# A change to a kernel

A Trainium2 kernel in raw Bass. Each change is traced through the code before it is run; then its result is given, and at the end why.

## The inputs

From the reference program:

~~~python
D_MODEL = 1024
BATCH = 1
SEQ = 512
DEPTH = 1
N_MEM = 256
D_MIX = D_MODEL
D_A = D_MIX // 4
D_B = D_MIX // 4
D_C = D_MIX // 2
H_A = 4
H_B = 4
H_C = 4
DH_A = D_A // H_A
DH_B = D_B // H_B
DH_C = D_C // H_C
CHUNK = 128
CONV_B = 31
CONV_C = 4
CONV_F = 3
N_XHEADS = 4
DH_X = D_MODEL // N_XHEADS
D_FF = ((8 * D_MODEL // 3 + 255) // 256) * 256
D_IN = 2 * D_A + 2 * D_B + 2 * D_C + 2 * H_C
RMS_EPS = 1e-6
LN_EPS = 1e-5
DEPTH_2 = 2
NSA_HEADS = 8
NSA_KV_GROUPS = 2
NSA_HPG = NSA_HEADS // NSA_KV_GROUPS
NSA_HEAD_DIM = 64
NSA_WIDTH = NSA_HEADS * NSA_HEAD_DIM
NSA_KV_WIDTH = NSA_KV_GROUPS * NSA_HEAD_DIM
NSA_N_KV = 6
CMP_BLOCK = 32
CMP_STRIDE = 16
SEL_BLOCK = 64
SEL_TOP_N = 16
WINDOW = 512
NSA_QBLOCK = 64
POOL_WINDOWS = (2, 4, 8, 16)
POOL_GROUPS = len(POOL_WINDOWS)
POOL_WIDTH = D_MODEL - NSA_WIDTH
POOL_GROUP_DIM = POOL_WIDTH // POOL_GROUPS
A_IN = NSA_WIDTH + NSA_N_KV * NSA_KV_WIDTH + 3 * NSA_HEADS + POOL_WIDTH
GLA_HEADS = 4
GLA_KEY_WIDTH = D_MODEL // 2
def setup_inputs(seed=0):
    out = dict(first_inputs(seed))
    for name, value in second_inputs(seed + 1).items():
        if name != "x":
            out[name + "_2"] = value
    return out
def setup_inputs(seed=0):
    import zlib
    import numpy as np
    out = dict(_drawn_inputs(seed))
    spreads = {}
    factors = {'b_igate': 64.0,
     'ln_a_g': 8.0,
     'ln_a_b': 8.0,
     'conv_b_b': 4.263,
     'gn_b_g': 8.0,
     'gn_b_b': 8.0,
     'conv_c_b': 3.972,
     'hn_c_g': 7.498,
     'skip_c': 8.0,
     'norm_x_g': 8.0,
     'norm_mem_g': 8.0,
     'norm_ffn_g': 4.052,
     'conv_f_b': 5.231,
     'a_cmp_pos_2': 7.066,
     'a_cmp_b1_2': 39.956,
     'c_gate_b_2': 5.258}
    for name, (base, spread) in spreads.items():
        noise = np.random.default_rng([zlib.crc32(name.encode()), seed]).standard_normal(out[name].shape)
        drawn = base * np.exp(spread * noise) if base else spread * noise
        out[name] = __import__('jax').numpy.asarray(drawn.astype(out[name].dtype))
    for name, factor in factors.items():
        out[name] = (out[name] * factor).astype(out[name].dtype)
    return out
~~~

## The kernel

This version passes the check below. Parts that the changes do not touch are left out, as marked.

~~~python
from contextlib import ExitStack
import numpy as np
import concourse.bass as bass
from concourse import mybir
F32 = mybir.dt.float32
F32R = mybir.dt.float32r
BF16 = mybir.dt.bfloat16
ACT = mybir.ActivationFunctionType
ALU = mybir.AluOpType
AX = mybir.AxisListType
P = 128
D = 1024
S = 512
MEM = 256
KC = D // P
# ... lines 16 to 18 left out
HID = 4096
GROUPS = HID // P // KC
CONV_B, CONV_C, CONV_F = 31, 4, 3
RING = 4
# ... lines 23 to 32 left out
START, END = {}, {}
_at = 0
for _name, _n in STAGES:
    START[_name], END[_name] = _at, _at + _n
    _at += _n
N_TILES = _at
NORMS = ["mix", "mem", "xat", "ffn", "fin", "ln1a", "ln2a", "ln1b"]
LAYER_NORMS = NORMS[5:8]
KEPT = ["ln1a", "ln2a", "ln1b"]
LATE = ["xat", "ffn", "fin"]
BEFORE_STAGE = {"mix": "mix_in", "xat": "xq", "ffn": "glu0", "fin": "nsa_in", "ln1a": "mlp_a", "ln2a": "gla_in",
                "ln1b": "mlp_b"}
HALF = KC // 2
# ... lines 46 to 68 left out
    at, out = 0, {}
# ... lines 70 to 80 left out
def weight_stream(i):
# ... lines 82 to 84 left out
    def add(w, cols, k0=0, kc=KC):
# ... lines 86 to 98 left out
    first = len(tiles)
# ... lines 100 to 104 left out
    for at, tile in zip(K_TILE + V_TILE, memory):
# ... lines 106 to 145 left out
    for at in (0, 32, 64):
# ... lines 147 to 166 left out
    for name, (at, n) in where.items():
# ... lines 168 to 218 left out
    for at in (0, 32, 64):
# ... lines 220 to 226 left out
def memory_map(nc):
    m = {}
    at = 16512
    def place(name, shape, dtype, offset):
        m[name] = nc.alloc_sbuf_tensor_at(name, [P] + shape, dtype, offset=offset, align_bytes=4)[:]
    def region(nbytes):
        nonlocal at
        start = at
        at += nbytes
        return start
# ... lines 237 to 247 left out
    place("x_hi", [KC, S], F32R, x)
    place("x_lo", [KC, S], F32R, x + 4 * KC * S)
    y = region(8 * KC * S)
    place("y_hi", [KC, S], F32R, y)
    place("y_lo", [KC, S], F32R, y + 4 * KC * S)
    place("z", [RING, S], F32, region(4 * RING * S))
    place("const", [columns(CONSTS)[1]], F32, region(4 * columns(CONSTS)[1]))
    place("par", [columns(PARAMS)[1]], F32, region(4 * columns(PARAMS)[1] + 140))
    place("alpha_b", [32], F32, region(4 * 32))
    place("alpha_g", [KC], F32, region(4 * KC))
# ... lines 258 to 263 stand in the diff
    arena = fill(at, [("sq", [2, S]), ("xt", [2, S]), ("r_late", [S]), ("mean", [S])])
    place("sum_hl", [2, S], F32R, arena - 4 * 4 * S)
    end = nc.sbuf_usable_end
    a = fill(arena, [("mem_k", [KC, MEM]), ("mem_v", [2, D])])
    place("mem_in", [KC, MEM], F32, arena)
# ... lines 269 to 317 left out
class Program:
# ... lines 319 to 321 left out
        self.acc = ctx.enter_context(nc.psum_tensor("acc", [P, RING, 512], F32))[:]
        self.misc = ctx.enter_context(nc.psum_tensor("misc", [P, 4, 512], F32))[:]
        self.sems = {}
        self.tables = [(self.m["const"], columns(CONSTS)[0]), (self.m["par"], columns(PARAMS)[0]),
                       (self.m["small1"], columns(SMALL1)[0]), (self.m["small2"], columns(SMALL2)[0])]
# ... lines 327 to 333 stand in the diff
    def values_bank(self, quarter):
        return (self.acc[:, 1], self.acc[:, 1], self.acc[:, 0], self.misc[:, 0])[quarter]
    def sem(self, name):
        if name not in self.sems:
            self.sems[name] = self.ctx.enter_context(self.nc.semaphore(name))
        return self.sems[name]
    def view(self, name):
        for tensor, where in self.tables:
            if name in where:
                at, n = where[name]
                return tensor[:, at:at + n]
        raise KeyError(name)
    def col(self, name, c, rows=P):
        return self.view(name)[0:rows, c:c + 1]
class Parts:
    def __init__(self, first, n, rest):
        self.first, self.n, self.rest = first, n, rest
# ... lines 351 to 355 left out
class Own:
    def __init__(self, engine, sem, base=0):
        self.engine, self.sem, self.base, self.n = engine, sem, base, 0
    def mark(self, instruction):
        instruction.then_inc(self.sem, 1)
        self.n += 1
        return self.n
    def settle(self, n=None):
        self.engine.wait_ge(self.sem, self.base + (self.n if n is None else n))
    def link(self, instruction):
        self.mark(instruction)
        self.settle()
def blk(b, n=P):
    return slice(b * n, (b + 1) * n)
def bf(ap):
    return ap.bitcast(F32)
def tensor_program(pr, pe):
    nc, m, acc, misc, sem = pr.nc, pr.m, pr.acc, pr.misc, pr.sem
    mm, turn = nc.tensor.matmul, nc.tensor.transpose
    ident, ones = pr.view("ident"), pr.view("ones")
    x_hi, x_lo, y_hi, y_lo = m["x_hi"], m["x_lo"], m["y_hi"], m["y_lo"]
    def claim(t):
        pe.wait_ge(sem("weights_split"), t + 1)
        if not isinstance(t, int) or t >= RING:
            pe.wait_ge(sem("tile_out"), t - RING + 1)
    def dense(t, slot, hi, lo, kc=KC, after=None):
        claim(t)
        out = acc[:, slot]
        for k in range(kc):
            mm(out, m["w_hi"][:, slot, k], hi[:, k], start=k == 0, stop=False)
            mm(out, m["w_hi"][:, slot, k], lo[:, k], start=False, stop=False)
            last = mm(out, m["w_lo"][:, slot, k], hi[:, k], start=False, stop=k == kc - 1)
            if k == kc - 1:
# ... lines 389 to 394 stand in the diff
            pe.wait_ge(sem("norm_kept"), KC * (KEPT.index(norm) + 1))
    def opening_of(t0, first_tile, hi, lo, high, ready, before, kc=KC, also=None, ready_before=None):
        slots = [(first_tile + j) % RING for j in range(3)]
        for j in range(3):
            claim(t0 + j)
        for k in range(kc):
            if also:
                also(k)
            pe.wait_ge(sem(high), before + k + 1)
# ... lines 404 to 407 left out
            for slot in slots:
                last = mm(acc[:, slot], m["w_hi"][:, slot, k], lo[:, k], start=False, stop=k == kc - 1)
                if k == kc - 1:
                    last.then_inc(sem("tile_done"), 1)
    def pair_opening(t0, hi, lo, high, ready, before, alone, free, also=None):
        slots = [(t0 + j) % RING for j in range(3)]
        def products(k, which):
            pe.wait_ge(sem(high), before + k + 1)
# ... lines 416 to 419 left out
            for slot in which:
                last = mm(acc[:, slot], m["w_hi"][:, slot, k], lo[:, k], start=False, stop=k == KC - 1)
                if k == KC - 1:
                    last.then_inc(sem("tile_done"), 1)
        if free:
            pe.wait_ge(sem("tile_out"), free)
        pe.wait_ge(sem("weights_split"), t0 + 1)
        pe.wait_ge(sem("weights_split"), t0 + 2)
        for k in range(alone):
            products(k, slots[:2])
        pe.wait_ge(sem("weights_split"), t0 + 3)
# ... lines 431 to 436 left out
    def tokens(t0, width, hi, lo, blocks, ready=None, beside=None, banks=None):
        per = TILE // width
        tiles = KC // per
        for j in range(tiles):
            pe.wait_ge(sem("weights_split"), t0 + j + 1)
            w_hi, w_lo = (m[w][:, (t0 + j) % RING].rearrange("p k n -> p (k n)") for w in ("w_hi", "w_lo"))
            for b in range(blocks):
                per_bank = 512 // width
                first, final = b % per_bank == 0, b % per_bank == per_bank - 1
                if banks is None:
                    if j == 0 and first:
                        pe.wait_ge(sem("tile_out"), t0 + b // per_bank - RING + 1)
# ... lines 449 to 459 left out
            last.then_inc(sem("tile_done"), 1)
            if beside:
                beside(j)
    def late_opening(t0, first_tile, norm):
        slots = [(first_tile + j) % RING for j in range(3)]
        before = chunks_before(norm)
        for j in range(3):
            slot = slots[j]
            claim(t0 + j)
            for k in range(KC - 1):
                pe.wait_ge(sem("norm_ready"), before + k + 1)
                mm(acc[:, slot], m["w_hi"][:, slot, k], x_hi[:, k], start=k == 0, stop=False)
                mm(acc[:, slot], m["w_hi"][:, slot, k], x_lo[:, k], start=False, stop=False)
                mm(acc[:, slot], m["w_lo"][:, slot, k], x_hi[:, k], start=False, stop=False)
            if j == 1:
                sum_squares(norm)
        pe.wait_ge(sem("norm_ready"), before + KC)
        for slot in slots:
            mm(acc[:, slot], m["w_hi"][:, slot, KC - 1], x_hi[:, KC - 1], start=False, stop=False)
            mm(acc[:, slot], m["w_hi"][:, slot, KC - 1], x_lo[:, KC - 1], start=False, stop=False)
            mm(acc[:, slot], m["w_lo"][:, slot, KC - 1], x_hi[:, KC - 1], start=False, stop=True).then_inc(sem("tile_done"), 1)
# ... lines 481 to 489 stand in the diff
        pe.wait_ge(sem("norm_added"), chunks_before(name) + KC)
        mm(pr.norm_banks(name, n)[1], ones, m["sum_sq"][:, 0:n], start=True, stop=True).then_inc(sem("norm_summed"), 1)
    def sum_features(name, part):
        i = LAYER_NORMS.index(name)
# ... lines 494 to 496 left out
            return
        first = START[BEFORE_STAGE[name]]
        summed = pr.norm_banks(name)[1]
        for x, (bank, parts) in enumerate(((misc[:, 0, :], "sum_hl"), (summed, "sq_hl"))):
# ... lines 501 to 511 stand in the diff
            mm(acc[:, slot], ones, m["const"][:, 0:S], start=True, stop=True)
    idle_products(1)
    sum_squares("mix")
    idle_products(2)
# ... lines 516 to 519 left out
    pair_opening(0, x_hi, x_lo, "norm_high", "norm_ready", 0, 4, 0, memory_norm)
# ... lines 521 to 527 left out
        last = turn(misc[:, 0, 16 + 4 * sb:20 + 4 * sb], m["row_em"][0:4, blk(sb)], ident[0:4, 0:4])
# ... lines 529 to 535 left out
    def mem_k(c):
        t = START["mem_kv"] + K_TILE[c]
        pe.wait_ge(sem("weights_split"), t + 1)
        pe.wait_ge(sem("tile_out"), START["mem_kv"] + (K_OUT[c - 1] if c else 0))
# ... lines 540 to 543 left out
        last.then_inc(sem("tile_done"), 1)
    def mem_v(j):
        t = START["mem_kv"] + V_TILE[j]
        pe.wait_ge(sem("weights_split"), t + 1)
        if j == 2:
            pe.wait_ge(sem("tile_out"), START["mem_kv"] + V_OUT[0])
        if j == 4:
            pe.wait_ge(sem("tile_out"), START["mem_kv"] + K_OUT[7])
        if j == 6:
            pe.wait_ge(sem("std_scaled"), 1)
        bank = pr.values_bank(j // 2)
        for b in range(MEM // P):
            out = bank[:, blk(b, 256)]
            for i in range(4):
                k = 4 * (j % 2) + i
                w_hi, w_lo = (m[w][:, t % RING].rearrange("p k n -> p (k n)")[:, blk(i, 256)] for w in ("w_hi", "w_lo"))
# ... lines 560 to 562 left out
        last.then_inc(sem("tile_done"), 1)
    def conv_mean(c):
        pe.wait_ge(sem("conv_b"), c + 1)
        mm(misc[:, 2 + c], pr.view("avg64"), m["conv_b"][:, c], start=True, stop=True).then_inc(sem("std_mean"), 1)
    def conv_var(c):
        pe.wait_ge(sem("std_sq"), c + 1)
        mm(misc[:, c], pr.view("avg64"), m["sq"][:, c], start=True, stop=True).then_inc(sem("std_var"), 1)
# ... lines 570 to 620 left out
    pe.wait_ge(sem("tile_out"), START["mem_kv"])
# ... lines 622 to 656 left out
    def xq_tile(c):
        t = xq + c
        slot = t % RING
        out = acc[:, (c + 1) % 2]
        pe.wait_ge(sem("weights_split"), t + 1)
        pe.wait_ge(sem("tile_out"), xq + (0, 1)[c - 3] if c < 5 else t - 1)
# ... lines 663 to 666 left out
        last.then_inc(sem("tile_done"), 1)
    def x_scores(head):
        pe.wait_ge(sem("tile_out"), xq + 2 * head + 2)
# ... lines 670 to 694 left out
                pe.wait_ge(sem("tile_out"), xq + 3)
# ... lines 696 to 724 left out
    def glu_group(g, first=0):
        t0, n, before = START["glu%d" % g], GLU_GROUPS[g], sum(GLU_GROUPS[:g])
# ... lines 727 to 736 left out
    t0 = START["nsa_in"]
    def nsa_tile(j, after=None):
        dense(t0 + j, (t0 + j) % RING, x_hi, x_lo, after=after)
    pe.wait_ge(sem("norm_rstd"), NORMS.index("fin") + 1)
    for tb in range(TB):
        last = turn(misc[:, 3, tb:tb + 1], m["r_late"][0:1, blk(tb)], ident[0:1, 0:1])
# ... lines 743 to 745 left out
    pe.wait_ge(sem("tile_out"), t0 + 3)
# ... lines 747 to 757 left out
        last = turn(misc[:, 2, tb * 32:tb * 32 + 24], m["gate_f"][0:24, blk(tb)], ident[0:24, 0:24])
# ... lines 759 to 766 left out
        last = mm(misc[:, 2, 128 + g * 64:192 + g * 64], m["hid_v"][rows_v, g].rearrange("p c n -> p (c n)"),
                  cmp_w2[rows_v], start=g == 0, stop=g == 1)
# ... lines 769 to 773 left out
            pe.wait_ge(sem("tile_out"), t0 + 7)
# ... lines 775 to 819 left out
        bank = misc[:, 2 + tb % 2]
# ... lines 821 to 837 left out
            pe.wait_ge(sem("tile_out"), t0 + 13)
# ... lines 839 to 851 left out
    pe.wait_ge(sem("tile_out"), END["nsa_in"])
# ... lines 853 to 865 left out
    def nsa_opening():
        first = START["nsa_out"]
# ... lines 868 to 870 left out
        for k in (4, 5, 6, 7, 0, 1, 2, 3):
# ... lines 872 to 882 left out
            for slot in slots:
                last = mm(acc[:, slot], m["w_hi"][:, slot, k], y_lo[:, k], start=False, stop=k == 3)
                if k == 3:
                    last.then_inc(sem("tile_done"), 1)
    def normed_stage(name, norm):
        for c in range(3, KC):
            if c == HALF + 1:
                sum_features(norm, 0)
            dense(START[name] + c, (START[name] + c) % RING, y_hi, y_lo)
# ... lines 892 to 899 stand in the diff
            if next_norm and c == HALF + 1:
                sum_features(next_norm, 0)
            dense(t0 + 8 + c, (START[name] + 8 + c) % RING, y_hi, y_lo)
# ... lines 903 to 909 stand in the diff
    def residual_turned(bank, b, half):
        for i in range(HALF):
            mm(bank[:, blk(i)], m["h"][:, HALF * half + i, blk(b)], ident, start=i == 0, stop=False, is_transpose=True)
    def closing(name, norm, high):
        g = GROUPS - 1
        t0 = START[name] + 16 * g
        opening(t0, START[name], norm)
        for j in range(3, 8):
            dense(t0 + j, (START[name] + j) % RING, x_hi, x_lo)
        pe.wait_ge(sem("tile_out"), t0)
        for b in range(TB):
            residual_turned(misc[:, b], b, 0)
        def products(bank, t, b, j):
            w_hi, w_lo = (m[w][:, t % RING].rearrange("p k n -> p (k n)") for w in ("w_hi", "w_lo"))
# ... lines 924 to 929 left out
        for j in range(4):
            t = t0 + 8 + j
            pe.wait_ge(sem("weights_split"), t + 1)
            pe.wait_ge(sem(high), g * 8 + 2 * j + 2)
            pe.wait_ge(sem("tile_out"), t0 + 2 * j + 2)
# ... lines 935 to 940 left out
            last.then_inc(sem("tile_done"), 1)
        pe.wait_ge(sem("closed_first"), TB)
        pe.sem_inc(sem("tile_done"), 1)
        pe.wait_ge(sem("tile_out"), t0 + 8)
        for b in range(TB):
            residual_turned(acc[:, b], b, 1)
        for b in range(TB):
            for j in range(4):
                pe.wait_ge(sem("weights_split"), t0 + 12 + j + 1)
# ... lines 950 to 956 left out
    pe.wait_ge(sem("tile_out"), START["gla_in"] + 1)
# ... lines 958 to 962 left out
    def r_tile(c, beside=None):
        t = START["gla_in"] + 17 + c
        slot = t % RING
        out = acc[:, 1 - c % 2]
        pe.wait_ge(sem("weights_split"), t + 1)
        pe.wait_ge(sem("tile_out"), START["gla_in"] + (14, 17)[c] if c < 2 else t - 1)
        for k in range(KC):
# ... lines 970 to 972 left out
            if k == KC - 1:
                last.then_inc(sem("tile_done"), 1)
# ... lines 975 to 988 left out
    def gla_updates(head, first, end):
        pe.wait_ge(sem("gla_kd"), head + 1)
        if head or first:
            pe.wait_ge(sem("gla_state"), 7 * head + first)
# ... lines 993 to 1001 left out
        bank = misc[:, 2 + tb // 2] if head == 3 else acc[:, 2 + tb // 2]
# ... lines 1003 to 1027 left out
        bank = misc[:, c // 7]
# ... lines 1029 to 1068 left out
    pe.wait_ge(sem("tile_out"), END["gla_in"] - 1)
# ... lines 1070 to 1073 left out
def scalar_program(pr, act):
    nc, m, acc, misc, sem = pr.nc, pr.m, pr.acc, pr.misc, pr.sem
    f = nc.scalar.activation
    z = m["z"]
    own = Own(act, sem("act_step"))
    def out(t, slot, dst, func=ACT.Copy, src=None, **more):
        act.wait_ge(sem("tile_done"), t + 1)
        f(dst, acc[:, slot] if src is None else src, func, **more).then_inc(sem("tile_out"), 1)
    def out_wide(t, last, dst, func=ACT.Copy, src=None):
        act.wait_ge(sem("tile_done"), last + 1)
        f(dst, acc[:, t % RING] if src is None else src, func).then_inc(sem("tile_out"), 1)
    def rsqrt(dst, src, scale, eps, name):
        own.link(f(dst, src, ACT.Ln, bias=eps, scale=scale))
        f(dst, dst, ACT.Exp, scale=-0.5).then_inc(sem(name), 1)
# ... lines 1088 to 1092 left out
    def high_chunks(name, high, keep, chunks=range(KC + 1)):
        before = chunks_before(name)
# ... lines 1095 to 1103 left out
    def rms_rstd(name, n=S):
        rstd, summed, _ = pr.norm_banks(name, n)
        act.wait_ge(sem("norm_summed"), NORMS.index(name) + 1)
        rsqrt(rstd, summed, 1.0 / D, RMS_EPS, "norm_rstd")
    def rms_high(name, hi, n=S, chunks=range(KC + 1)):
        banks = pr.norm_banks(name, n)[2]
        def high(k):
            f(hi[:, k], banks[k % 3], ACT.Copy).then_inc(sem("norm_high"), 1)
        high_chunks(name, high, None, chunks)
    def residual_rms(name, t0, gain):
        logs()
        for k in range(KC):
            act.wait_ge(sem("tile_out"), t0 + k + 1)
            if k >= 2:
                act.wait_ge(sem("norm_ready"), chunks_before(name) + k - 1)
            own.link(f(pr.late_bank(k), m["h"][:, k], ACT.Copy, scale=pr.col(gain, k)))
            f(m["x_hi"][:, k], pr.late_bank(k), ACT.Copy).then_inc(sem("norm_high"), 1)
            square(name, k, m["h"])
        act.wait_ge(sem("norm_summed"), NORMS.index(name) + 1)
        rsqrt(m["r_late"], pr.norm_banks(name)[1], 1.0 / D, RMS_EPS, "norm_rstd")
# ... lines 1124 to 1132 stand in the diff
                act.wait_ge(sem("ln_sum"), 2 * i + 2)
                f(m["sum_hl"][:, 0], misc[:, 3, :], ACT.Copy).then_inc(sem("ln_high"), 1)
                act.wait_ge(sem("norm_added"), chunks_before(name) + KC - 1)
# ... lines 1136 to 1153 stand in the diff
        square("mix", k, m["h"])
    rms_rstd("mix")
    rms_high("mix", m["x_hi"])
    act.wait_ge(sem("mem_in"), 16)
# ... lines 1158 to 1162 left out
    act.wait_ge(sem("tile_done"), 1)
    own.mark(f(z[0:4, 0], acc[0:4, 0], ACT.Identity, bias=pr.col("b_igate", 0, 4)))
    fr, rt = z[0:4, 1], m["row_t"][0:4]
    out(0, 0, fr, ACT.Identity, src=acc[32:36, 0], bias=pr.col("b_fgate", 0, 4))
# ... lines 1167 to 1169 left out
    act.wait_ge(sem("tile_out"), 1)
    own.link(f(rt, fr, ACT.Abs))
    own.link(f(rt, rt, ACT.Exp, scale=-1.0))
    f(rt, rt, ACT.Ln, bias=1.0).then_inc(sem("row_ln"), 1)
# ... lines 1174 to 1180 left out
    act.wait_ge(sem("tile_out"), 9)
# ... lines 1182 to 1205 left out
    def qkv_out(head):
        for x, dst in enumerate((m["q_c"], m["k_c"])):
            act.wait_ge(sem("qkv"), 3 * head + x + 1)
            f(dst, misc[:, x, :], ACT.Copy, scale=(float(P) ** -0.5, 1.0)[x]).then_inc(sem("qkv_out"), 1)
        act.wait_ge(sem("qkv"), 3 * head + 3)
        f(m["v_c"][:, :, 0:P], acc[:, 2].rearrange("p (b n) -> p b n", b=TB), ACT.Copy).then_inc(sem("qkv_out"), 1)
    def mem_k(c):
        out(START["mem_kv"] + K_TILE[c], 0, m["mem_k"][:, c], src=acc[:, 0, 0:MEM])
    def mem_v(quarter):
        act.wait_ge(sem("tile_done"), START["mem_kv"] + V_TILE[2 * quarter + 1] + 1)
        f(m["mem_v"][:, :, blk(quarter, 256)], pr.values_bank(quarter).rearrange("p (b n) -> p b n", b=2), ACT.Copy)\
            .then_inc(sem("tile_out"), 2)
# ... lines 1218 to 1220 left out
    def cell_gain(head):
        act.wait_ge(sem("cell_turned"), head + 1)
        bank = acc[:, 3]
        f(bank, bank, ACT.Copy, scale=pr.col("hn_c_g", head)).then_inc(sem("cell_gained"), 1)
# ... lines 1225 to 1246 left out
    for c in range(2):
        f(m["ya_hi"][:, c], m["y_mix"][:, c], ACT.Copy).then_inc(sem("y_high"), 1)
# ... lines 1249 to 1257 left out
    act.wait_ge(sem("tile_done"), END["mem_kv"])
    act.wait_ge(sem("y_b"), 2)
    for c in range(2, KC):
        if c >= 4:
            act.wait_ge(sem("cell_y"), c - 3)
        f(m["y_hi"][:, c], m["y_mix"][:, c], ACT.Copy).then_inc(sem("y_high"), 1)
# ... lines 1264 to 1273 left out
    def x_probabilities(head):
# ... lines 1275 to 1277 left out
        for mb in range(2):
            f(m["pt_x"][:, head % 2, mb], misc[:, 2 + mb, :], ACT.Copy).then_inc(sem("xa_pt"), 1)
    def x_high(head):
        for e in range(2):
            c = 2 * head + e
            act.wait_ge(sem("xa_o"), c + 1)
            f(m["y_hi"][:, c], misc[:, e] if head == 3 else acc[:, 2 + e], ACT.Copy).then_inc(sem("xa_high"), 1)
# ... lines 1285 to 1297 left out
    def glu_group(g):
        t0, before = START["glu%d" % g], sum(GLU_GROUPS[:g])
        for j in range(GLU_GROUPS[g]):
# ... lines 1301 to 1303 left out
            act.wait_ge(sem("tile_out"), t)
            f(m["g_act"][:, j % 2], acc[:, gate], ACT.Gelu).then_inc(sem("tile_out"), 1)
            act.wait_ge(sem("glu_product"), before + j + 1)
            f(m["y_hi"][:, j], acc[:, up], ACT.Copy).then_inc(sem("glu_high"), 1)
# ... lines 1308 to 1312 left out
    t0 = START["nsa_in"]
    act.wait_ge(sem("tile_out"), t0 + 1)
# ... lines 1315 to 1318 left out
    f(m["gate_t"], misc[:, 2, 0:P].rearrange("p (b n) -> p b n", b=TB)[:, :, 0:24], ACT.Copy).then_inc(sem("gate_t"), 1)
    act.wait_ge(sem("cmp_zeroed"), 1)
    act.wait_ge(sem("cmp_hidden"), 1)
    bias, rows_k, rows_v = m["cmp_bias"][:, 0:1], blk(0, 64), blk(1, 64)
    own.link(f(bias, misc[:, 0, 2 * N_CMP:2 * N_CMP + 1], ACT.Identity, bias=pr.col("cmp_b1", 0)))
    hidden = misc[:, 0, 0:2 * N_CMP].rearrange("p (g n) -> p g n", g=2)
    f(m["hid_k"][rows_k, :, 0:N_CMP], hidden[rows_k], ACT.Gelu_apprx_tanh, bias=bias[rows_k]).then_inc(sem("cmp_act"), 1)
    f(m["hid_v"][rows_v, :, :, 0:N_CMP], hidden[rows_v].unsqueeze(2).to_broadcast([64, 2, 4, N_CMP]), ACT.Gelu_apprx_tanh,
      bias=bias[rows_v]).then_inc(sem("cmp_act"), 1)
    act.wait_ge(sem("cmp_kv"), 1)
    for g in range(2):
        f(m["kc"][blk(g, 64), g], misc[blk(g, 64), 1, 0:32], ACT.Copy).then_inc(sem("cmp_kv_out"), 1)
# ... lines 1331 to 1338 left out
    def n_exp(b):
# ... lines 1340 to 1344 left out
        for g in range(2):
            for i in range(heads):
                last = f(m["p_n"][:, b % 3, g, i * n:(i + 1) * n], acc[:, b % 2 * 2 + g, i * n:(i + 1) * n], ACT.Exp,
                         bias=m["n_neg"][:, b % 3, g, i:i + 1], accum_out=m["n_sum"][:, b % 3, g, i:i + 1])
# ... lines 1349 to 1356 left out
    act.wait_ge(sem("tile_out"), t0 + 13)
    act.wait_ge(sem("tile_done"), t0 + 15)
    for tb in range(TB):
        last = f(m["v_br"][:, tb],
                 misc[:, 3 * (tb // 2), blk(tb % 2, 256)].rearrange("p (r n) -> p r n", n=64), ACT.Copy,
                 scale=m["r_col"][:, tb:tb + 1])
        if tb % 2:
            last.then_inc(sem("tile_out"), 1)
    act.wait_ge(sem("cmp_turned"), 1)
    f(m["pct"][:, 0:4], misc[:, 1, :].rearrange("p (j n) -> p j n", j=4), ACT.Copy).then_inc(sem("cmp_pt"), 1)
    pool_high(1)
    for b in range(len(BATCHES)):
# ... lines 1369 to 1375 left out
        f(m["pt_n"][:, b % 2, :, 0:n], misc[:, 0:2, 0:n], ACT.Copy).then_inc(sem("n_pt"), 1)
# ... lines 1377 to 1384 left out
    def mlp(name, norm):
        def up(g):
            for j in range(8):
                t, slot = g * 16 + (START[name] + j), (START[name] + j) % RING
                act.wait_ge(sem("tile_done"), t + 1)
# ... lines 1390 to 1393 left out
                f(m["y_hi"][:, j], acc[:, slot], ACT.Copy).then_inc(sem(name + "_high"), 1)
# ... lines 1395 to 1400 left out
    t0 = START["gla_in"]
    act.wait_ge(sem("tile_done"), t0 + 1)
    f(m["a_hl"][0:96], acc[0:96, t0 % RING], ACT.Copy).then_inc(sem("gla_a_high"), 1)
    act.wait_ge(sem("tile_out"), t0 + 1)
# ... lines 1405 to 1408 left out
    gz, gt, gb = m["gz"], m["gt"], m["gb"]
    def gla_gate(head):
        gz, gt, gb = gate_buffers(m, head)
# ... lines 1412 to 1416 left out
        own.link(f(gt, gt, ACT.Exp, scale=-1.0))
        f(gt, gt, ACT.Ln, bias=1.0).then_inc(sem("gla_ln"), 1)
    def gla_exps(head):
        gz, gt, gb = gate_buffers(m, head)
        act.wait_ge(sem("gla_b"), head + 1)
        f(gz, gb, ACT.Exp, scale=1.0 / 16).then_inc(sem("gla_exp"), 1)
        f(gt, gb, ACT.Exp, scale=-1.0 / 16).then_inc(sem("gla_exp"), 1)
    def gla_last(head):
        gz, gt, gb = gate_buffers(m, head)
# ... lines 1426 to 1428 left out
        f(gz, gz, ACT.Exp, scale=1.0 / 16).then_inc(sem("gla_exp"), 1)
    def v_out(part):
        t = t0 + 9 + 4 * part
        for b in range(TB):
            if b < TB - 1:
                act.wait_ge(sem("gla_v"), (TB - 1) * part + b + 1)
                f(m["v_g"][:, b, blk(part, 512)], acc[:, (t + b) % RING], ACT.Copy).then_inc(sem("tile_out"), 1)
# ... lines 1436 to 1458 left out
    def gla_kd(head):
# ... lines 1460 to 1462 left out
        f(m["kd_tok"][:, head % 2], misc[:, 3, :].rearrange("p (b n) -> p b n", b=TB), ACT.Copy).then_inc(sem("gla_kd"), 1)
    def o_bank(head, tb):
        bank = misc[:, 2 + tb // 2] if head == 3 else acc[:, 2 + tb // 2]
# ... lines 1466 to 1495 left out
    def y_high(first, end):
        act.wait_ge(sem("gla_o"), 16)
        for c in range(first, end):
            act.wait_ge(sem("gla_gained"), c + 1)
            f(m["y_hi"][:, c], m["r_g"][c], ACT.Copy).then_inc(sem("gla_high"), 1)
# ... lines 1501 to 1514 left out
def vector_program(pr, dve):
    nc, m, acc, misc, sem = pr.nc, pr.m, pr.acc, pr.misc, pr.sem
    v = nc.vector
    z, h, xt = m["z"], m["h"], m["xt"]
    own = Own(dve, sem("dve_step"))
    def split(src, hi, lo, name, step=own):
        step.link(v.tensor_copy(hi, src))
        v.tensor_tensor(lo, src, bf(hi), ALU.subtract).then_inc(sem(name), 1)
    def add_squares(name, k, n=S):
        if k == 0:
            return
        before = chunks_before(name)
# ... lines 1527 to 1530 left out
        elif before:
            dve.wait_ge(sem("norm_summed"), NORMS.index(name))
        v.tensor_tensor(running if k < KC - 1 else m["sum_sq"][:, 0:n], running, m["sq"][:, k % 2, 0:n], ALU.add)\
            .then_inc(sem("norm_added"), 1 if k > 1 else 2)
    def scaled_chunks(name, scale, low, also=None):
        before = chunks_before(name)
        kept = KC * KEPT.index(name) if name in KEPT else None
        dve.wait_ge(sem("norm_rstd"), NORMS.index(name) + 1)
        for k in range(KC):
            if k >= 3:
                dve.wait_ge(sem("norm_ready"), before + k - 2)
                if kept is not None:
                    dve.wait_ge(sem("norm_kept"), kept + k - 2)
            scale(k).then_inc(sem("norm_scaled"), 1)
# ... lines 1545 to 1551 left out
    def rms(name, src, gain, hi, lo, n=S):
        rstd, _, banks = pr.norm_banks(name, n)
        def scale(k):
# ... lines 1555 to 1558 left out
    def residual_rms(name, add):
        def low(k):
            dve.wait_ge(sem("norm_high"), chunks_before(name) + k + 1)
            v.tensor_tensor(m["x_lo"][:, k], pr.late_bank(k), bf(m["x_hi"][:, k]), ALU.subtract).then_inc(sem("norm_ready"), 1)
# ... lines 1563 to 1566 left out
            if k >= 2:
                add_squares(name, k - 1)
        low(KC - 1)
        add_squares(name, KC - 1)
    def residual_ln(name, t0, add):
# ... lines 1572 to 1577 stand in the diff
                dve.wait_ge(sem("tile_out"), t0 + k + 1)
                if k < HALF - 1:
                    own.link(v.tensor_tensor(part, part, h[:, k], ALU.add))
                else:
                    v.tensor_tensor(total, part, h[:, k], ALU.add).then_inc(sem("ln_sum"), 1)
        dve.wait_ge(sem("ln_mean"), 2 * i + 1)
        for k in range(HALF):
            v.scalar_tensor_tensor(h[:, k], sums, -1.0 / (HALF * P), h[:, k], ALU.mult, ALU.add)\
# ... lines 1586 to 1590 left out
        for k in range(HALF, KC):
            add(k)
            dve.wait_ge(sem("tile_out"), t0 + k + 1)
            if k < KC - 2:
                own.link(v.tensor_tensor(part, part, h[:, k], ALU.add))
            elif k < KC - 1:
                v.tensor_tensor(part, part, h[:, k], ALU.add).then_inc(sem("ln_sum"), 1)
            if k == HALF:
                for early in range(1, HALF):
# ... lines 1600 to 1623 stand in the diff
        scaled_chunks(name, scale, low, next_centre)
    def take(t, slot, c, first=None):
        dve.wait_ge(sem("tile_out"), t)
        dve.wait_ge(sem("tile_done"), t + 1)
        if first is not None:
            own.link(v.tensor_tensor(first, acc[:, slot], h[:, c], ALU.add))
        v.tensor_tensor(h[:, c], acc[:, slot], h[:, c], ALU.add).then_inc(sem("tile_out"), 1)
    def out_late(t, slot, dst, src=None, factor=None):
        dve.wait_ge(sem("tile_out"), t)
        dve.wait_ge(sem("tile_done"), t + 1)
# ... lines 1634 to 1636 left out
            v.tensor_tensor(dst, src, r, ALU.mult).then_inc(sem("tile_out"), 1)
        else:
            v.scalar_tensor_tensor(dst, src, factor, r, ALU.mult, ALU.mult).then_inc(sem("tile_out"), 1)
    def stage_add(name):
        def add(k, first=None):
# ... lines 1642 to 1647 left out
    for j, bias in enumerate(("ln1_b", "ln2_b")):
# ... lines 1649 to 1669 left out
        dve.wait_ge(sem("tile_out"), 3 + 2 * pair)
        before = own.n
# ... lines 1672 to 1686 left out
    for c in range(2):
        dve.wait_ge(sem("tile_out"), 7 + c)
        dve.wait_ge(sem("tile_done"), 8 + c)
        v.tensor_tensor(m["b_in"][:, c, CONV_B - 1:], acc[:, (7 + c) % RING], z[:, 2 + c], ALU.mult)\
            .then_inc(sem("tile_out"), 1)
    dve.wait_ge(sem("rows"), 1)
    v.tensor_tensor(li, row("row_F"), li, ALU.subtract).then_inc(sem("rows"), 1)
# ... lines 1694 to 1696 left out
    v.tensor_tensor(row("row_em"), row("row_F"), row("row_M"), ALU.subtract).then_inc(sem("rows"), 1)
    for head in range(4):
        own.mark(v.scalar_tensor_tensor(ws[:, head], pr.view("causal_T"), -1.0, ws[:, head], ALU.is_ge, ALU.mult))
    dve.wait_ge(sem("tile_out"), 9)
    dve.wait_ge(sem("xconv"), 4)
    before = own.n
# ... lines 1703 to 1714 left out
    dve.wait_ge(sem("tile_out"), 15)
# ... lines 1716 to 1719 left out
        last = v.bn_aggr(m["v_mv"][:, tb], m["v_stats"][:, tb])
# ... lines 1721 to 1732 left out
    before = own.n - TB
# ... lines 1734 to 1738 left out
        last = v.tensor_tensor(vt[:, tb], vt[:, tb], pr.view("ln_a_b"), ALU.add)
# ... lines 1740 to 1747 left out
    def cell_diagonal(head):
        dve.wait_ge(sem("w_off"), 3 * head + 3)
        dve.wait_ge(sem("row_cols_out"), 1)
        for sb in range(TB):
            if head:
                dve.wait_ge(sem("p_c"), 4 * head)
            v.scalar_tensor_tensor(m["w_c"][:, sb, blk(sb)], acc[:, 3, blk(sb)], m["g_col"][:, sb, head:head + 1],
                                   pr.view("causal_T"), ALU.add, ALU.add).then_inc(sem("w_masked"), 1)
    def cell_weights(head):
        for sb, bank, at, counted in ((0, misc[:, 0], 0, 1), (1, misc[:, 1], 0, 2), (3, misc[:, 1], 3 * P, 2),
                                      (2, acc[:, 2], 0, 3)):
# ... lines 1759 to 1795 left out
        bank = acc[:, 3]
# ... lines 1797 to 1800 left out
    dve.wait_ge(sem("tile_out"), START["mem_kv"])
# ... lines 1802 to 1809 left out
    for c in range(2):
        dve.wait_ge(sem("y_high"), c + 1)
        v.tensor_tensor(m["ya_lo"][:, c], m["y_mix"][:, c], bf(m["ya_hi"][:, c]), ALU.subtract).then_inc(sem("y_ready"), 1)
# ... lines 1813 to 1816 left out
    for c in range(2, KC):
        dve.wait_ge(sem("y_high"), c + 1)
        v.tensor_tensor(m["y_lo"][:, c], m["y_mix"][:, c], bf(m["y_hi"][:, c]), ALU.subtract).then_inc(sem("y_ready"), 1)
    residual_rms("xat", stage_add("mix_out"))
    dve.wait_ge(sem("norm_rstd"), NORMS.index("xat") + 1)
# ... lines 1822 to 1868 left out
        t0, before = START["glu%d" % g], sum(GLU_GROUPS[:g])
# ... lines 1870 to 1874 left out
            dve.wait_ge(sem("tile_done"), t + 1)
# ... lines 1876 to 1879 left out
            dve.wait_ge(sem("tile_done"), t + 2)
            own.link(v.tensor_tensor(up, up, m["r_late"], ALU.mult))
            dve.wait_ge(sem("tile_out"), t + 1)
# ... lines 1883 to 1886 left out
            dve.sem_inc(sem("tile_out"), 1)
# ... lines 1888 to 1896 left out
    t0 = START["nsa_in"]
# ... lines 1898 to 1907 left out
        dve.wait_ge(sem("tile_out"), t)
        dve.wait_ge(sem("tile_done"), t + 1)
# ... lines 1910 to 1914 left out
        last.then_inc(sem("tile_out"), 1)
# ... lines 1916 to 1953 left out
    dve.wait_ge(sem("tile_out"), t0 + 9)
# ... lines 1955 to 2065 left out
                    .then_inc(sem("tile_out"), 1)
        def down(g, c, first=None):
# ... lines 2068 to 2076 left out
    t0 = START["gla_in"]
    gz, gt, gb = m["gz"], m["gt"], m["gb"]
# ... lines 2079 to 2081 left out
        .then_inc(sem("tile_out"), 1)
# ... lines 2083 to 2088 left out
    def gate_sums(head):
        gz, gt, gb = gate_buffers(m, head)
# ... lines 2091 to 2093 left out
    def gated_inputs(head):
        gz, gt, gb = gate_buffers(m, head)
# ... lines 2096 to 2103 left out
    def decayed_keys(head):
        gz, gt, gb = gate_buffers(m, head)
# ... lines 2106 to 2184 left out
    def closing_norm(b, pieces):
        mean, r = m["close_mv"][:, b, 0:1], m["close_r"][:, b:b + 1]
# ... lines 2187 to 2293 left out
~~~

## The check

Each version is built for the chip and then run in the instruction-level simulator with its race detector on. The run must end, and the outputs must be finite and agree with the reference within bounds. A version can fail by a data race, a semaphore race, a deadlock, NaN or inf, wrong values, a read of memory that it has not written, or a refusal by the build. The simulator fills memory that was never written with NaN and refuses most reads of bytes that still belong to an earlier tile.

## Change 1, to the kernel above

~~~diff
--- before.py
+++ after.py
@@ -258,6 +258,10 @@
     place("ident_h", [P], BF16, region(2 * P))
     place("causal_h", [P], BF16, region(2 * P))
     place("ones_r", [P], F32R, region(4 * P))
+    place("gb_r", [KC, 4], F32R, region(4 * 4 * KC))
+    place("gb_f", [KC], F32, region(4 * KC))
+    place("gb_cols", [4], F32, region(16))
+    place("gb_sum", [2], F32, region(8))
     small = region(4 * max(columns(SMALL1)[1], columns(SMALL2)[1]))
     place("small1", [columns(SMALL1)[1]], F32, small)
     place("small2", [columns(SMALL2)[1]], F32, small)
@@ -327,7 +331,7 @@
     def norm_banks(self, name, n=S):
         if name == "mem":
             return self.misc[:, 0, MEM:2 * MEM], self.misc[:, 0, 0:n], [self.misc[:, b, 0:n] for b in (3, 1, 2)]
-        fourth = (START[BEFORE_STAGE[name]] + 3) % RING
+        fourth = (START[BEFORE_STAGE[name]] + (0 if name in LAYER_NORMS else 3)) % RING
         return self.misc[:, 2], self.misc[:, 1], [self.misc[:, 3], self.misc[:, 1], self.acc[:, fourth]]
     def late_bank(self, k):
         return self.misc[:, 3 * (k % 2)]
@@ -389,6 +393,29 @@
                 last.then_inc(sem("tile_done"), 1)
             if after:
                 after(k)
+    def plain_opening(norm):
+        i, first = LAYER_NORMS.index(norm), START[BEFORE_STAGE[norm]]
+        slot = first % RING
+        claim(first)
+        for k in range(KC):
+            pe.wait_ge(sem("plain_ready"), KC * i + k + 1)
+            mm(acc[:, slot], m["w_hi"][:, slot, k], x_hi[:, k], start=k == 0, stop=False)
+            mm(acc[:, slot], m["w_hi"][:, slot, k], x_lo[:, k], start=False, stop=False)
+            last = mm(acc[:, slot], m["w_lo"][:, slot, k], x_hi[:, k], start=False, stop=k == KC - 1)
+            last.then_inc(sem("plain_read" if k < KC - 1 else "tile_done"), 1)
+        pe.wait_ge(sem("plain_cols_out"), i + 1)
+        opening(first + 1, first + 1, norm)
+    def plain_columns(norm):
+        i, first = LAYER_NORMS.index(norm), START[BEFORE_STAGE[norm]]
+        slot = first % RING
+        out = acc[:, (first + 1) % RING, 0:4]
+        pe.wait_ge(sem("weights_split"), first + 1)
+        pe.wait_ge(sem("tile_out"), first - 2)
+        pe.wait_ge(sem("plain_gb"), i + 1)
+        for k in range(KC):
+            mm(out, m["w_hi"][:, slot, k], m["gb_r"][:, k], start=k == 0, stop=False)
+            last = mm(out, m["w_lo"][:, slot, k], m["gb_r"][:, k], start=False, stop=k == KC - 1)
+        last.then_inc(sem("plain_cols"), 1)
     def opening(t0, first_tile, norm):
         opening_of(t0, first_tile, x_hi, x_lo, "norm_high", "norm_ready", chunks_before(norm))
         if norm in KEPT:
@@ -481,9 +508,9 @@
     def stage(name, hi, lo, n, at=0, norm=None):
         if norm in LATE:
             late_opening(START[name], START[name], norm)
-        elif norm:
-            opening(START[name], START[name], norm)
-        for i in range(3 if norm else 0, n):
+        elif norm in LAYER_NORMS:
+            plain_opening(norm)
+        for i in range(4 if norm in LAYER_NORMS else 3 if norm else 0, n):
             t = START[name] + at + i
             dense(t, t % RING, hi, lo)
     def sum_squares(name, n=S):
@@ -501,11 +528,11 @@
             pe.wait_ge(sem("ln_low"), 2 * i + x + 1)
             for part in range(2):
                 mm(bank, m["ones_r"], m[parts][:, part], start=part == 0, stop=False)
+        plain_columns(name)
         pe.wait_ge(sem("tile_out"), first)
         mm(misc[:, 0, :], ones, m["h"][:, KC - 1], start=False, stop=True).then_inc(sem("ln_mean"), 1)
         pe.wait_ge(sem("norm_sq"), chunks_before(name) + KC)
         mm(summed, ones, m["sq"][:, (KC - 1) % 2], start=False, stop=True).then_inc(sem("norm_summed"), 1)
-        idle_products(4, first % RING)
     pe.wait_ge(sem("const_in"), 16)
     def idle_products(n, slot=0):
         for _ in range(n):
@@ -892,8 +919,12 @@
         sum_features(norm, 1)
     def mlp_group(name, g, norm, high, next_norm=None):
         t0 = g * 16 + START[name]
-        opening(t0, START[name], norm)
-        for j in range(3, 8):
+        plain = isinstance(g, int) and g == 0
+        if plain:
+            plain_opening(norm)
+        else:
+            opening(t0, START[name], norm)
+        for j in range(4 if plain else 3, 8):
             dense(t0 + j, (START[name] + j) % RING, x_hi, x_lo)
         opening_of(t0 + 8, START[name] + 8, y_hi, y_lo, high, "tile_out", g * 8, ready_before=t0)
         for c in range(3, KC):
@@ -903,7 +934,8 @@
         if next_norm:
             sum_features(next_norm, 1)
     def mlp(name, norm, high, next_norm=None):
-        with pe.Fori(0, GROUPS - 1) as g:
+        mlp_group(name, 0, norm, high)
+        with pe.Fori(1, GROUPS - 1) as g:
             mlp_group(name, g, norm, high)
         if next_norm:
             mlp_group(name, GROUPS - 1, norm, high, next_norm)
@@ -1124,9 +1156,14 @@
     def residual_ln(name, t0):
         logs()
         i = LAYER_NORMS.index(name)
+        gain, at = name[:3] + "_g", KC * (name[3] == "b")
+        first = START[BEFORE_STAGE[name]]
+        def plain_high(k):
+            f(m["x_hi"][:, k], m["h"][:, k], ACT.Copy, scale=pr.col(gain, at + k)).then_inc(sem("plain_high"), 1)
         for k in range(HALF):
             act.wait_ge(sem("ln_centred"), HALF * i + k + 1)
             square(name, k, m["h"])
+            plain_high(k)
         rstd, _, banks = pr.norm_banks(name)
         for k in range(HALF, KC):
             if k == KC - 1:
@@ -1136,18 +1173,29 @@
                 f(m["sq_hl"][:, 0], rstd, ACT.Copy).then_inc(sem("ln_high"), 1)
             act.wait_ge(sem("tile_out"), t0 + k + 1)
             square(name, k, m["h"])
+            plain_high(k)
+        act.wait_ge(sem("plain_cols"), i + 1)
+        f(m["gb_cols"], acc[:, (first + 1) % RING, 0:4], ACT.Copy).then_inc(sem("plain_cols_out"), 1)
         act.wait_ge(sem("ln_mean"), 2 * i + 2)
         f(m["sq"][:, 0], misc[:, 0, :], ACT.Square, scale=1.0 / D).then_inc(sem("ln_mean_sq"), 1)
+        f(m["mean"], misc[:, 0, :], ACT.Copy).then_inc(sem("plain_mean"), 1)
         act.wait_ge(sem("ln_var"), i + 1)
         rsqrt(rstd, rstd, 1.0, LN_EPS, "norm_rstd")
-        bias, at = name[:3] + "_b", KC * (name[3] == "b")
+        bias = name[:3] + "_b"
         alpha_b = m["alpha_b"][:, 16 * (name[2] == "2"):]
         def high(k):
+            if k < KC - 1:
+                act.wait_ge(sem("plain_read"), (KC - 1) * i + k + 1)
+            else:
+                act.wait_ge(sem("tile_done"), first + 1)
             f(m["x_hi"][:, k], banks[k % 3], ACT.Identity, bias=pr.col(bias, at + k)).then_inc(sem("norm_high"), 1)
         def keep(k):
             f(m["h"][:, k], banks[k % 3], ACT.Identity, scale=ALPHA, bias=alpha_b[:, at + k:at + k + 1])\
                 .then_inc(sem("norm_kept"), 1)
         high_chunks(name, high, keep)
+        act.wait_ge(sem("plain_fixed"), i + 1)
+        act.wait_ge(sem("norm_kept"), KC * (KEPT.index(name) + 1))
+        own.link(f(acc[:, first % RING], z[:, first % RING], ACT.Identity, bias=m["gb_sum"][:, 1:2]))
     logs()
     for k in range(KC):
         act.wait_ge(sem("x_in%d" % (k // HALF)), 16)
@@ -1572,6 +1620,28 @@
         i = LAYER_NORMS.index(name)
         total, part, sums = m["sum_h"], misc[:, 3, :], misc[:, 0, :]
         rstd, summed, banks = pr.norm_banks(name)
+        gain, at = name[:3] + "_g", KC * (name[3] == "b")
+        first = START[BEFORE_STAGE[name]]
+        gb, bias = m["gb_r"], pr.view(name[:3] + "_b")[:, at:at + KC]
+        own.mark(v.tensor_scalar(m["gb_f"], pr.view(gain)[:, at:at + KC], -1.0 / D, None, ALU.mult))
+        own.mark(v.tensor_copy(gb[:, :, 1], bias))
+        own.settle()
+        own.mark(v.tensor_copy(gb[:, :, 0], m["gb_f"]))
+        own.mark(v.tensor_tensor(gb[:, :, 3], bias, bf(gb[:, :, 1]), ALU.subtract))
+        own.settle()
+        v.tensor_tensor(gb[:, :, 2], m["gb_f"], bf(gb[:, :, 0]), ALU.subtract).then_inc(sem("plain_gb"), 1)
+        def plain_low(k):
+            dve.wait_ge(sem("plain_high"), KC * i + k + 1)
+            v.scalar_tensor_tensor(m["x_lo"][:, k], h[:, k], pr.col(gain, at + k), bf(m["x_hi"][:, k]),
+                                   ALU.mult, ALU.subtract).then_inc(sem("plain_ready"), 1)
+        def plain_fix():
+            slot = first % RING
+            dve.wait_ge(sem("plain_cols_out"), i + 1)
+            own.mark(v.tensor_tensor(m["gb_sum"], m["gb_cols"][:, 0:2], m["gb_cols"][:, 2:4], ALU.add))
+            dve.wait_ge(sem("tile_done"), first + 1)
+            own.settle()
+            own.link(v.scalar_tensor_tensor(z[:, slot], m["mean"], m["gb_sum"][:, 0:1], acc[:, slot], ALU.mult, ALU.add))
+            v.tensor_tensor(z[:, slot], z[:, slot], rstd, ALU.mult).then_inc(sem("plain_fixed"), 1)
         for k in range(HALF):
             add(k, part if k == 0 else None)
             if k:
@@ -1600,24 +1670,33 @@
                     add_squares(name, early)
             if k < KC - 1:
                 add_squares(name, k)
+            if k == HALF:
+                for early in range(HALF):
+                    plain_low(early)
             if k == KC - 2:
                 for x, (whole, parts) in enumerate(((part, "sum_hl"), (rstd, "sq_hl"))):
                     dve.wait_ge(sem("ln_high"), 2 * i + x + 1)
                     v.tensor_tensor(m[parts][:, 1], whole, bf(m[parts][:, 0]), ALU.subtract).then_inc(sem("ln_low"), 1)
+            if k < KC - 1:
+                plain_low(k)
         dve.sem_inc(sem("norm_added"), 1)
-        gain, at = name[:3] + "_g", KC * (name[3] == "b")
         dve.wait_ge(sem("norm_summed"), NORMS.index(name) + 1)
         dve.wait_ge(sem("ln_mean_sq"), i + 1)
         v.scalar_tensor_tensor(rstd, summed, 1.0 / D, m["sq"][:, 0], ALU.mult, ALU.subtract).then_inc(sem("ln_var"), 1)
         def centre(k):
             return own.mark(v.scalar_tensor_tensor(h[:, k], sums, -1.0 / D, h[:, k], ALU.mult, ALU.add))
+        dve.wait_ge(sem("plain_mean"), i + 1)
         centred = [centre(k) for k in range(2)]
         def scale(k):
+            if k == 2:
+                plain_fix()
             own.settle(centred[k])
             return v.scalar_tensor_tensor(banks[k % 3], h[:, k], pr.col(gain, at + k), rstd, ALU.mult, ALU.mult)
         def next_centre(k):
             if k + 2 < KC:
                 centred.append(centre(k + 2))
+            if k == 0:
+                plain_low(KC - 1)
         def low(k):
             return v.scalar_tensor_tensor(m["x_lo"][:, k], banks[k % 3], pr.col(name[:3] + "_b", at + k),
                                           bf(m["x_hi"][:, k]), ALU.add, ALU.subtract)
~~~

### Trace

1. The hunks, in order.
   - Memory map: `gb_r` [8,4] F32R (128 B), `gb_f` (32 B), `gb_cols` (16 B), `gb_sum` (8 B) go in before `small`.
   - `norm_banks`: for layer norms the third bank becomes `acc[:, first % RING]` instead of slot first+3.
   - PE: new `plain_opening` and `plain_columns`, with semaphores `plain_ready`, `plain_read`, `plain_cols`, `plain_cols_out`, `plain_gb`.
   - `stage`: layer norms take `plain_opening`, then tiles from 4.
   - `sum_features`: `plain_columns` added, `idle_products(4, ...)` removed.
   - `mlp_group` and `mlp`: group 0 is unrolled, and the loop starts at 1.
   - ACT: `plain_high`, column copy, `mean`, waits in `high`, final write of `acc[first]`.
   - DVE: `gb_r` build, `plain_low`, `plain_fix`, placement of the calls.

2. Space and names. Growth is 184 bytes per partition. The total cannot be formed because the arena lines are left out. 184 is a multiple of 4, so every shifted start keeps the 4-byte alignment of `align_bytes=4`. `sum_hl` is placed relative to `arena` and moves with it.

3. Algebra. `gb_f` = -g/D. Columns 0 and 2 hold its high and low parts, columns 1 and 3 those of the bias. `gb_sum` adds 0+2 and 1+3, giving -Wᵀg/D and Wᵀb. `mean` is a copy of `misc[:,0]`, the sum over D and not the mean. So `mean*gb_sum0 + acc` is Wᵀ(g(h - sum/D)), then times rstd, then plus Wᵀb. That equals the tile on the normalised input. `centre` subtracts the same sum/D from every h chunk, so both paths use the same h.

4. Build of `gb_r` on DVE. The Trainium skill (VectorE page) warns that DRAIN does not make a same-engine read-after-write safe. `gb_f` and column 1 are marked and settled before column 0 and column 3 read them. A second `own.settle()` precedes the column 2 write that increments `plain_gb`. One increment therefore covers all four. Rewriting for i=1 follows `plain_cols_out` of i=0, hence PE's reads.

5. `plain_columns` bank. It writes `acc[:, (first+1)%RING, 0:4]`, whose last tile is first-3. The wait `tile_out >= first-2` means that tile is out. `start=k==0` opens the group. ACT copies after `plain_cols`, and PE reopens the bank only after `plain_cols_out`, in `plain_opening`. Weights of tile `first` are covered by `weights_split >= first+1`, and they are still needed and not released, since `tile_done` for that tile comes later.

6. Does PE deadlock in `sum_features`? It needs `ln_low`, so DVE at k=6 needs `ln_high`. ACT gives these at its k=7, after `plain_high(6)`, whose waits are `tile_out` for k=6 and the square. `norm_added` KC-1=7 is met by `add_squares(6)`: the counts are 2,1,1,1,1,1 for k=1..6. DVE has issued that before the `ln_high` wait. DVE then meets `plain_low(6)`. ACT reaches `plain_cols` after `plain_high(7)`, and PE's `plain_cols` does not need ACT past that point. No cycle.

7. First-half chunks. ACT runs k=0..3: `ln_centred`, square, `plain_high(k)`. The square slots are freed by `add_squares(1..3)`, which DVE issues at k=4 before the four `plain_low(early)` calls. `plain_low(4)` follows, then 5 and 6. Chunk 7 is taken in `next_centre(0)`. Its ready count is 8i+8, and the order of the increments is 0..7, as PE waits.

8. Is h changed before the plain products read it? `centre(0)` and `centre(1)` are issued after `plain_low(0)` and `plain_low(1)`, each behind `plain_high`. `centre(7)` is issued at k=5, after `plain_low(7)` at k=0. `keep(k)` writes h later still, behind `norm_scaled`.

9. Reuse of `x_hi` and `x_lo`. In mlp the earlier readers are up tiles, done before the down tiles in PE order. The TensorE page states that matmuls complete in program order. `ln_centred` follows a down tile, so `plain_high(0)` is safe. The rewrite in `high(k)` waits `plain_read` 7i+k+1, and for k=7 `tile_done >= first+1`. Each increment sits on the last product of chunk k, so both halves are free; `low(k)` follows `norm_high`. Whether another buffer lies over `x_hi` is in left-out lines.

10. Does `plain_fix` stall? It runs before `scale(2)` and waits `tile_done >= first+1`, which needs `plain_ready` for chunk 7, supplied at k=0. Of the product counts, `high(0)` and `high(1)` need only `plain_read` 1 and 2 of this norm, so whatever place the hidden body gives `low(0)` and `low(1)`, no wait points forward. `plain_cols_out` was given before ACT's `ln_mean` wait.

11. The shared bank `acc[first]`. Products finish, then `plain_fix` reads it with `own.link` before `scale(2)` overwrites it. `z` carries the value. The wait for `mean` is `plain_mean`, met before `centre(0)`; it also keeps ACT's two reads of `misc[:,0]` apart from DVE's reads of the same bank. Each of the two DVE writes of `z` there has one PSUM tensor: `acc` in the first, `rstd` in the second. The second reads z after the link.

12. ACT's final write `f(acc[first], z, ..., gb_sum[1])`. It waits `plain_fixed` and all eight `norm_kept`. The bank served chunks 2 and 5, so DVE's `low(5)` must be over. No `norm_ready` wait is printed. `norm_kept` 8 needs `norm_scaled` of chunk 7, and DVE is a strict FIFO. If `low(5)` is issued before `scale(7)`, then it precedes that increment. The loop body is in left-out lines; the printed wait before `scale(7)` shows only `low(4)` done. `residual_rms` ends with a lone `low(KC-1)`, which suggests a lag of one chunk and so the safe order, but it is not proof. This is the weakest link.

13. Who reads `acc[first]` afterwards? In mlp ACT does, behind `own.link`. In gla_in ACT copies to `a_hl` first and increments `gla_a_high`. `tile_done` first+1 was already given, so a DVE reader needs an ACT event; the printed ACT order supplies `gla_a_high`. PE's next write there is tile first+4, which claims `tile_out >= first+1`.

14. Tile counts. `plain_opening` increments `tile_done` once for `first`, then three for first+1..first+3. The rest start at 4, so eight per up half. Claim for first+3 needs `tile_out >= first`, already waited. The gla_in call is left out, so its n is not checked here.

15. mlp loops. GROUPS = 4, so old groups 0,1,2 are now 0 and Fori(1,3), with group 3 as before or in `closing`. In group 0 t0 = START[name]. The wait bases are g*8 = 0 and t0, as integers. Groups 1 and 2 use the old opening, in `mlp_a` on slots 0,1,2, with norm counts already met. Fine.

16. Buffers across layers. `gb_cols` for i+1 follows `plain_fixed` of i. `gb_sum` is rewritten after later tiles that follow ACT's linked read. The removed idle products fed nothing.

17. Weighing. No printed line gives a certain fault: counts agree, the cancellation is mild because h is already shifted, and hi/lo splits are kept. The riskiest access is ACT's write into `acc[first]` beside `low(5)`; `norm_kept` at 8 through `norm_scaled` closes it provided the lag is one chunk. A race there, or an unseen overlay on `x_hi` now written earlier, is what could still fail. The forecast is that it passes.

Verdict before the run: it passes the check (chance of passing: 73 in 100).

### Result

The version passed the check. It also gave the right result on a Trainium2 chip.

## Why change 1 passed

A near version failed with a data race:

~~~text
PsumBankConflict: PSUM bank conflict (core 0): Activation READ(misc) and the earlier DVE READ(misc) both use PSUM bank 4, partitions 0-31, and nothing orders them: the earlier instruction is DVE instruction #850 and engine Activation is only synchronized with DVE instructions through #848.
[cut]
~~~

From that version to this one:

~~~diff
--- before.py
+++ after.py
@@ -1179,7 +1179,7 @@
         act.wait_ge(sem("ln_mean"), 2 * i + 2)
         f(m["sq"][:, 0], misc[:, 0, :], ACT.Square, scale=1.0 / D).then_inc(sem("ln_mean_sq"), 1)
+        f(m["mean"], misc[:, 0, :], ACT.Copy).then_inc(sem("plain_mean"), 1)
         act.wait_ge(sem("ln_var"), i + 1)
         rsqrt(rstd, rstd, 1.0, LN_EPS, "norm_rstd")
-        f(m["mean"], misc[:, 0, :], ACT.Copy).then_inc(sem("plain_mean"), 1)
         bias = name[:3] + "_b"
         alpha_b = m["alpha_b"][:, 16 * (name[2] == "2"):]
@@ -1639,5 +1639,4 @@
             dve.wait_ge(sem("plain_cols_out"), i + 1)
             own.mark(v.tensor_tensor(m["gb_sum"], m["gb_cols"][:, 0:2], m["gb_cols"][:, 2:4], ALU.add))
-            dve.wait_ge(sem("plain_mean"), i + 1)
             dve.wait_ge(sem("tile_done"), first + 1)
             own.settle()
@@ -1687,4 +1686,5 @@
         def centre(k):
             return own.mark(v.scalar_tensor_tensor(h[:, k], sums, -1.0 / D, h[:, k], ALU.mult, ALU.add))
+        dve.wait_ge(sem("plain_mean"), i + 1)
         centred = [centre(k) for k in range(2)]
         def scale(k):
~~~

The easiest place to break is `misc[:, 0]`, which ACT and DVE both read near the end of `residual_ln`. ACT reads it twice: the `ACT.Square` that increments `ln_mean_sq`, and the new `f(m["mean"], misc[:, 0, :], ACT.Copy)`. DVE reads it as `sums` in every `centre(k)`. `acc` takes four banks and `misc` follows, so this is likely the message's bank 4.

In the near version the copy stood after `act.wait_ge(sem("ln_var"), i + 1)` and the rsqrt. DVE had incremented `ln_var` and gone straight on to `centre(0)` and `centre(1)`; it waited for `plain_mean` only in `plain_fix`, before `scale(2)`. The message gives an Activation read against DVE #850, with ACT synchronised only through #848. The pair is likely the mean copy against one of the first two centres, and #848 likely the `ln_var` instruction.

Here the copy stands before the `ln_var` wait, and `dve.wait_ge(sem("plain_mean"), i + 1)` stands before `centred = [centre(k) for k in range(2)]`. Both ACT reads therefore finish before DVE's first centre read, and ACT reads the bank no more in this norm.

The rule is in the message and in the Trainium skill's PSUM page: two engines may not use one bank and quadrant at once, reads against reads included. Data order alone does not satisfy it. The near version was not run on a chip.

The trace in hindsight. The forecast was right. Step 11 decided it: `plain_mean`, "met before `centre(0)`", also "keeps ACT's two reads of `misc[:,0]` apart from DVE's reads of the same bank". The last step ranked a different access first, ACT's write to `acc[first]` beside `low(5)`. The pass settles that doubt for the simulator, and the chip gave the right result.

Step 12 rested on the left-out loop of `scaled_chunks`. Step 14 did not check n of the gla_in call. Step 15's "slots 0,1,2" rests on START values that are not printed; the code gives `(first_tile + j) % RING`. Step 9's possible overlay on `x_hi` was left open, and the pass shows no harm from it.

To carry over. When a change adds a read of a PSUM bank on one engine, check that a semaphore orders it against the other engine's reads of that bank as well as its writes. A wait that stands only before the copied value is used can come too late.
